# A change to a kernel

A Trainium2 kernel in raw Bass. Each change is traced through the code before it is run; then its result is given, and at the end why.

## The inputs

From the reference program:

~~~python
D_MODEL = 2048
BATCH = 1
SEQ = 256
DEPTH = 1
N_MEM = 256
NORM_EPS = 1e-6
SSD_WIDTH = D_MODEL // 2
SSD_HEAD_DIM = 64
SSD_HEADS = SSD_WIDTH // SSD_HEAD_DIM
SSD_GROUPS = 2
SSD_HEADS_PER_GROUP = SSD_HEADS // SSD_GROUPS
SSD_STATE = 128
SSD_CONV = 4
SSD_CHUNK = 128
SSD_CONV_DIM = SSD_WIDTH + 2 * SSD_GROUPS * SSD_STATE
SSD_IN = SSD_WIDTH + SSD_CONV_DIM + SSD_HEADS
RWKV_WIDTH = D_MODEL - SSD_WIDTH
RWKV_HEAD_DIM = 64
RWKV_HEADS = RWKV_WIDTH // RWKV_HEAD_DIM
RWKV_DECAY_RANK = 96
RWKV_AAA_RANK = 96
RWKV_GATE_RANK = 256
RWKV_IN = 3 * RWKV_WIDTH + RWKV_DECAY_RANK + RWKV_AAA_RANK + RWKV_GATE_RANK
RWKV_LN_EPS = 64e-5
MIX_WIDTH = SSD_WIDTH + RWKV_WIDTH
D_IN = SSD_IN + RWKV_IN
XATTN_HEADS = 4
XATTN_HEAD_DIM = D_MODEL // XATTN_HEADS
D_FF = 4 * D_MODEL
GRID_W = 64
CTX_LEN = 256
D_MIX = D_MODEL
HEAD_DIM = 128
NA_WIDTH = D_MIX // 2
NA_HEADS = NA_WIDTH // HEAD_DIM
NA_KH = 8
NA_KW = 16
FN_WIDTH = D_MIX // 4
FN_GROUPS = 4
HY_ORDER = 2
HY_BANDS = 16
def setup_inputs(seed=0):
    out = dict(first_inputs(seed))
    for name, value in second_inputs(seed + 1).items():
        if name != "x":
            out[name + "_2"] = value
    return out
def setup_inputs(seed=0):
    import zlib
    import numpy as np
    out = dict(_drawn_inputs(seed))
    spreads = {}
    factors = {'norm_mix_g': 2.709,
     'ssd_conv_b': 6.753,
     'ssd_norm_g': 4.999,
     'rwkv_w2': 7.308,
     'rwkv_a0': 4.184,
     'rwkv_k_k': 4.581,
     'rwkv_k_a': 3.123,
     'rwkv_ln_w': 8.0,
     'rwkv_ln_b': 8.0,
     'norm_x_g': 8.0,
     'norm_mem_g': 8.0,
     'norm_ffn_g': 3.398,
     'final_norm_g': 2.852,
     'norm1_g_2': 8.0,
     'norm2_g_2': 21.844,
     'na_rpb_2': 64.0,
     'hy_conv_b_2': 40.078,
     'hy_b1_2': 7.274,
     'hy_b2_2': 8.0,
     'hy_freq_2': 8.0,
     'hy_bias_2': 8.0,
     'mix_norm_g_2': 35.392,
     'ffn_conv_b_2': 24.304,
     'final_norm_g_2': 20.679}
    for name, (base, spread) in spreads.items():
        noise = np.random.default_rng([zlib.crc32(name.encode()), seed]).standard_normal(out[name].shape)
        drawn = base * np.exp(spread * noise) if base else spread * noise
        out[name] = jnp.asarray(drawn.astype(out[name].dtype))
    for name, factor in factors.items():
        out[name] = (out[name] * factor).astype(out[name].dtype)
    return out
~~~

## The kernel

This version passes the check below. Parts that the changes do not touch are left out, as marked.

~~~python
from contextlib import ExitStack
from itertools import accumulate, islice
import concourse.bass as bass
from concourse import mybir
F32 = mybir.dt.float32
F32R = mybir.dt.float32r
ACT = mybir.ActivationFunctionType
ALU = mybir.AluOpType
AX_X = mybir.AxisListType.X
ADD, SUB, MUL, MAX, MIN = ALU.add, ALU.subtract, ALU.mult, ALU.max, ALU.min
P = 128
T = 256
NR = 6
NH = 4
CS = 1024
NA0 = 6
WK = 2
WV = 4
WA = 0.15
RW = 1.25
ROUT = 3.0
NA1 = 9
NA2 = 12
NA3 = 15
NA4 = 22
CN = 512
XSC = 512.0 ** -0.5
NSC = 128.0 ** -0.5
COLS = [("norm_mix_g", 16), ("conv_w", 48), ("conv_b", 12), ("ssd_g", 8), ("ssd_d", 8), ("dt_bias", 1),
        ("a_log", 1), ("mu", 28), ("w0", 8), ("a0", 8), ("k_k", 8), ("k_a", 8), ("r_k", 8), ("ln_w", 8),
        ("ln_b", 8), ("norm_x_g", 16), ("norm_mem_g", 16), ("norm_ffn_g", 16), ("final_g", 16), ("c", 16),
        ("c_ctx", 16), ("ada_b", 96), ("norm1_g", 16), ("norm2_g", 16), ("hy_cw", 36), ("hy_cb", 12),
        ("mix_g", 16), ("ff_cw", 132), ("ff_cb", 44), ("hy_bias", 8), ("final_g2", 16), ("hy_b1", 1),
        ("hy_b2", 1), ("hy_freq", 1), ("one", 1), ("eps6", 1), ("eps64", 1), ("zero", 1)]
MATS = ["ident", "ones", "bones"]
MATS1 = ["cm", "l1", "t1", "t2", "t4", "t8", "t16", "t32", "strict", "incl"]
def offsets(items):
    out, at = {}, 0
    for name, n in items:
        out[name] = at
        at += n
    return out, at
class Count:
    def __init__(self, sem, by):
        self.sem, self.by, self.n, self.points, self.total = sem, by, 0, {}, 0
    def up(self, *points):
        self.n += self.by
        for point in points:
            self.points[point] = self.n
        return self.sem, self.by
    def at(self, *point):
        return self.sem, self.points.get(point[0] if len(point) == 1 else point, self.by)
    def now(self):
        return self.sem, self.n
# ... lines 55 to 70 left out
class Dry:
    def __getattr__(self, name):
        return self
    def __call__(self, *a, **k):
        return self
class Side:
    def __init__(self, *parts):
        self.parts, self.seen, self.due = list(parts), set(), 0.0
    def step(self):
        while self.parts:
# ... lines 81 to 84 left out
            if isinstance(got, str):
                self.seen.add(got)
                return 1.0
            return 1.0 if got is None else got
        return 0.0
    def beside(self, product, every=1.0):
        for weight in product:
            self.due = min(self.due, 0.0) + every * (1.0 if weight is None else weight)
            while self.due > 0 and self.parts:
                self.due -= self.step()
    def upto(self, label):
        while label not in self.seen and self.parts:
            self.step()
# ... lines 98 to 117 left out
def weave(main, extra, per):
    n = 0
    for weight in main:
        yield weight
        n += 1
        if n % per == 0:
            for other in islice(extra, 2):
                yield other
class Ahead:
    def __init__(self, split):
        self.split, self.next = split, 0
    def __call__(self, e, i):
        while self.next <= i:
            self.split(e, self.next)
# ... lines 132 to 134 left out
def build(nc, A_, out):
    top = ExitStack()
    with top:
# ... lines 138 to 143 left out
        def scope(side="left"):
# ... lines 145 to 164 left out
        m1 = {n: M1[:, i * P:(i + 1) * P] for i, n in enumerate(MATS1)}
# ... lines 166 to 229 left out
        mask = {n: M1C[:, i, 0:64] for i, n in enumerate(["eye"] + MATS1[1:])}
# ... lines 231 to 272 left out
        BI = new("bi", [P, 2, 2, T])
# ... lines 274 to 314 left out
        w_in = [landing(f"chunk{i}") for i in range(NR)]
        hi, lo, mm = count("hi"), count("lo"), count("mm")
        ev_a, ev_v = count("evac_act"), count("evac_dve")
        ada = Stage(count, "ada")
        fn, spt, ssd, mem, rw, mx = (Stage(count, n) for n in ("fnorm", "spec", "ssd", "mem", "rwkv", "mix"))
# ... lines 320 to 328 left out
        def chunk(w, k0, k, m, c0, n):
            chunks.append((A_[w][(k0 + k) * P:(k0 + k + m) * P, c0:c0 + n].rearrange("(k p) n -> p k n", p=P), m, n))
            return len(chunks) - 1, k, m
        def plan(name, w, k0, kt, spans, by, together=1):
            PL[name] = []
            for group in [spans[:together]] + [[span] for span in spans[together:]]:
                ck = min(CS // group[0][1], 4)
                ids = [[] for _ in group]
                for (c0, n), mine in zip(group, ids):
                    PL[name].append((len(blocks_made), c0, n, mine))
                    blocks_made.append(by)
                for k in range(0, kt, ck):
                    m = min(ck, kt - k)
                    for (c0, n), mine in zip(group, ids):
                        mine.append(chunk(w, k0, k, m, c0, n))
                        yield
        def in_order(blocks):
            return sorted((i, bi, ci, g, n, k0, m, ids) for bi, (g, c0, n, ids) in enumerate(blocks)
                          for ci, (i, k0, m) in enumerate(ids))
        def cols(a, b, step=CN):
            return [(c, min(step, b - c)) for c in range(a, b, step)]
        def plan_ada(name, a, b):
            PL[name] = []
            for n in range(a, b):
                PL[name].append((n, []))
                for k in range(0, 16, 2):
                    PL[name][-1][1].append(chunk("ada_w_2", 0, k, 2, 512 * n, 512))
# ... lines 356 to 360 left out
        PL = {}
# ... lines 362 to 365 left out
        made(weave(plan("xk", "xattn_wk", 0, 16, cols(0, 2048, 256), "v"), woven, WK))
        made(weave(plan("xv", "xattn_wv", 0, 16, cols(0, 2048, 256), "a"), woven, WV))
# ... lines 368 to 387 left out
        nth = {i: n for n, i in enumerate(halved)}
        upto = list(accumulate(i not in plain for i in range(len(chunks))))
        def reach(i, ahead):
            return min(halved[min(upto[i] - 1 + ahead, len(halved) - 1)], i + NR - 4 + ahead)
# ... lines 392 to 402 left out
        def product_done(e, name):
            e.wait_ge(*mm.at("chunk", final(name)))
# ... lines 405 to 416 left out
        def split_hi(e, i):
            if i not in plain:
                landed(e, i)
                if nth[i] >= NH:
                    e.wait_ge(*mm.at("chunk", halved[nth[i] - NH]))
                e.activation(high(i), view(WRAW[i % NR], i), ACT.Copy).then_inc(*hi.up(i))
        def split_lo(e, i):
            if i not in plain:
                e.wait_ge(*hi.at(i))
                if nth[i] >= NH:
                    e.wait_ge(*mm.at("chunk", halved[nth[i] - NH]))
# ... lines 428 to 430 left out
        def stream(e, split, ahead, blocks, evac=None, post=None, carry=None, per=1, last=None):
            done = []
            t = 0
            for i, bi, ci, g, n, k0, m, ids in in_order(blocks):
                split(e, reach(i, ahead))
                if bi == 0 and carry:
                    carry(e, ci)
                if last and bi == len(blocks) - 1:
                    last(e, ci)
# ... lines 440 to 442 left out
                if i == ids[-1][0]:
                    nt = per * (2 if n == 224 else n // 128)
                    for q in range(nt):
                        if evac:
                            evac(e, g, q, t, "blk" if q == nt - 1 else "part")
                        done.append(t)
                        t += 1
        def gemm_p(e, blocks, pairs, need, starts=None, carry=None):
            for bi, (g, c0, n, ids) in enumerate(blocks):
                at = starts(n) if starts else [128 * j for j in range(n // 128)]
                for ci, (i, k0, m) in enumerate(ids):
                    e.wait_ge(*lo.at(i))
                    if bi == 0:
                        need(e, k0 + m - 1)
                    if k0 == 0:
# ... lines 458 to 460 left out
                    for j, s in enumerate(at):
                        for r, (XH, XL) in enumerate(pairs):
                            q = j * len(pairs) + r
                            o = tile_of(g, q)
                            for kk in range(m):
                                k = k0 + kk
                                last = i == ids[-1][0] and kk == m - 1
# ... lines 468 to 470 left out
                                x = e.matmul(o, w_lo[:, kk, s:s + 128], XH[:, k, :], start=False, stop=last, skip_group_check=True)
                                ends = [("tile", g, t) for t in range(q - q % 2, q + 1)] if last and (q % 2 or q == nt - 1) else []
                                if kk == m - 1 and j == len(at) - 1 and r == len(pairs) - 1:
                                    ends.append(("chunk", i))
                                if ends:
                                    x.then_inc(*mm.up(*ends))
                    if bi == 0 and carry:
                        carry(e, ci)
                    yield
        def gemm_wide_p(e, blocks, X, need, carry=None):
            for i, bi, ci, g, n, k0, m, ids in in_order(blocks):
                e.wait_ge(*lo.at(i))
                if bi == 0:
                    need(e, k0 + m - 1)
                if k0 == 0:
                    banks_free(e, g)
                w_hi, w_lo = high(i), low(i)
                for j in range(n // 128):
                    s = 128 * j
                    for kk in range(m):
                        k = k0 + kk
                        last = i == ids[-1][0] and kk == m - 1
                        e.matmul(both_of(g, j), w_hi[:, kk, s:s + 128], X[:, k, :], start=k == 0, stop=False, skip_group_check=True)
                        x = e.matmul(first_of(g, j), w_lo[:, kk, s:s + 128], X[:, k, 0:T], start=False, stop=last, skip_group_check=True)
                    ends = [("tile", g, j)] if last else []
                    if j == n // 128 - 1:
                        ends.append(("chunk", i))
                    if ends:
                        x.then_inc(*mm.up(*ends))
                if bi == 0 and carry:
                    carry(e, ci)
                yield
        def both_of(g, q):
            return PSUM[:, 2 * (g % 2) + q, :]
        def first_of(g, q):
            return PSUM[:, 2 * (g % 2) + q, 0:T]
        def second_of(g, q):
            return PSUM[:, 2 * (g % 2) + q, T:2 * T]
        def gemm_tok_p(e, blocks, lhs, need):
            for bi, (g, c0, n, ids) in enumerate(blocks):
                for i, k0, m in ids:
                    e.wait_ge(*lo.at(i))
                    if bi == 0:
                        need(e, k0 + m - 1)
                    if k0 == 0:
                        banks_free(e, g)
                    w_hi, w_lo = high(i), low(i)
                    for r, (XH, XL, sl) in enumerate(lhs):
                        o = tok_tile(g, r, n)
                        for kk in range(m):
                            k = k0 + kk
                            last = i == ids[-1][0] and kk == m - 1
                            e.matmul(o, XH[:, k, sl], w_hi[:, kk, 0:n], start=k == 0 and r * n % 512 == 0, stop=False,
                                     skip_group_check=True)
                            e.matmul(o, XL[:, k, sl], w_hi[:, kk, 0:n], start=False, stop=False, skip_group_check=True)
                            x = e.matmul(o, XH[:, k, sl], w_lo[:, kk, 0:n], start=False, stop=last, skip_group_check=True)
                            per = 512 // n
                            ends = [("tile", g, t) for t in range(r - r % per, r + 1)] if last and r % per == per - 1 else []
                            if kk == m - 1 and r == len(lhs) - 1:
                                ends.append(("chunk", i))
                            if ends:
                                x.then_inc(*mm.up(*ends))
                    yield
        def tok_tile(g, r, n):
            return PSUM[:, 2 * (g % 2) + r * n // 512, r * n % 512:r * n % 512 + n]
        def tok_stream(e, split, ahead, blocks, nr, evac=None):
            for bi, (g, c0, n, ids) in enumerate(blocks):
                for i, k0, m in ids:
                    split(e, reach(i, ahead))
                    yield
                if evac:
                    for r in range(nr):
                        evac(e, g, r, bi, n, "blk" if r == nr - 1 else "part")
        def ada_first_g(e):
            e.memset(SF[:, 16:31, :], 0.0).then_inc(*ada.g.up("sf"))
        def ada_first_a(e):
            sf = SF[:, :, :].rearrange("p k m -> p m k")
            e.wait_ge(*d_pk.at("all"))
            e.activation(sf[:, 0, 0:16], cols_of("c", 0, 16), ACT.Silu)
            e.activation(sf[:, 1, 0:16], cols_of("c_ctx", 0, 16), ACT.Silu).then_inc(*ada.a.up("sf"))
        def ada_first_v(e):
            e.wait_ge(*d_mt.at("all"))
            e.reduce_max(CB[:, :], ident.rearrange("p (c r) -> p r c", r=32)[:, 0:2, :], AX_X).then_inc(*ada.v.up("comb"))
        def ada_bank(n):
            return (1 if NA0 <= n < NA2 else 0) + 2 * (n % 2)
        def ada_p(e, name, mo, weight=None):
            def gather(n):
                e.wait_ge(*ada.a.at("mo", n))
                for j in range(4):
                    x = e.matmul(PSUM[:, ada_bank(n), 2 * j:2 * j + 2], mo[:, 128 * j:128 * j + 128], CB[:, :], start=True, stop=True)
                x.then_inc(*ada.p.up(("mod", n)))
            for n, ids in PL[name]:
                for ci, (i, k0, m) in enumerate(ids):
                    if n == 0 and ci == 0:
                        e.wait_ge(*ada.g.at("sf"))
                        e.wait_ge(*ada.a.at("sf"))
                        e.wait_ge(*ada.v.at("comb"))
                    if ci == 0 and n > 1:
                        e.wait_ge(*ada.v.at("mod", n - 2))
                    landed(e, i)
                    if ci % 2:
                        before = ids[ci - 1][0]
                        for k in range(k0 - 2, k0 + 2):
# ... lines 574 to 576 left out
                        ends = [("chunk", before), ("chunk", i)]
                        x.then_inc(*mm.up(*(ends + [("ada", n)] if k0 == 14 else ends)))
# ... lines 579 to 582 left out
        def ada_a(e, name, mo, hi_to, weight=None):
            def gathered(n):
                e.wait_ge(*mm.at("ada", n))
# ... lines 586 to 588 left out
            for n, ids in PL[name]:
                for ci, (i, k0, m) in enumerate(ids):
                    hi_to(e, reach(i, 3))
# ... lines 592 to 595 left out
        def ada_v(e, name, lo_to, weight=None):
# ... lines 597 to 600 left out
            for n, ids in PL[name]:
                for ci, (i, k0, m) in enumerate(ids):
                    lo_to(e, reach(i, 2))
# ... lines 604 to 607 left out
        def ada_g(e, name, weight=None):
            for _, ids in PL[name]:
                for _ in ids:
                    yield weight
        def norm_a(e, s, src, tmp, rs, n_eps, H, gain=None, shift=None, need=None):
# ... lines 613 to 616 left out
            for g in range(1, 4):
                if g > 1:
                    e.wait_ge(*s.g.at("sum", g - 1))
# ... lines 620 to 641 left out
        def norm_g(e, s, tmp):
            yield
            for g in range(1, 4):
# ... lines 645 to 648 left out
                e.tensor_tensor(tmp[:, 0:4, :], tmp[:, 0:4, :], tmp[:, 4:8, :], ADD).then_inc(*s.g.up(("sum", g)))
# ... lines 650 to 657 left out
        def norm_p(e, s, tmp, need=None):
# ... lines 659 to 662 left out
            e.wait_ge(*s.g.at("sum", 3))
# ... lines 664 to 711 left out
        def mem_a(e):
# ... lines 713 to 715 left out
            for g in range(1, 4):
                if g > 1:
                    e.wait_ge(*mem.g.at("sum", g - 1))
# ... lines 719 to 725 left out
        def mem_g(e):
            for g in range(1, 4):
# ... lines 728 to 730 left out
                e.tensor_tensor(TM2[:, 0:4, :], TM2[:, 0:4, :], TM2[:, 4:8, :], ADD).then_inc(*mem.g.up(("sum", g)))
        def mem_p(e):
# ... lines 733 to 735 left out
            e.wait_ge(*mem.g.at("sum", 3))
# ... lines 737 to 749 left out
        def mem_high(e, g):
            e.wait_ge(*mm.at("chunk", PL["in_rwkv"][-1][3][g][0]))
# ... lines 752 to 780 left out
        def spectrum_p(e):
            d = [HD[:, i, :] for i in range(3)]
            yield
            for layer, (wt, rhs) in enumerate(((FW1, ZT[:, :]), (FW2, d[2]))):
# ... lines 785 to 815 left out
        def spectrum_v(e):
            d = [HD[:, i, :] for i in range(3)]
            yield
            for layer, bias in enumerate(("hy_b1", "hy_b2")):
# ... lines 820 to 865 left out
        def ssd_evac_a(e, g, q, t, what):
            e.wait_ge(*mm.at("tile", g, q))
# ... lines 868 to 875 left out
        def rwkv_evac_a(e, g, q, t, what):
            e.wait_ge(*mm.at("tile", g, q))
            e.activation(U(t), tile_of(g, q), ACT.Copy).then_inc(*ev_a.up((what, g), ("rwkv", t)))
        CONV = [8, 9, 10, 11] + list(range(8))
        def ssd_v(e):
            e.wait_ge(*ev_a.at("ssd", 20))
            e.wait_ge(*fills.at("xpad"))
            for n, j in enumerate(CONV):
# ... lines 884 to 974 left out
        def ssd_a(e):
            for n, j in enumerate(CONV):
# ... lines 977 to 1023 left out
        def ssd_p(e):
# ... lines 1025 to 1223 left out
        def half_v(e, hf):
# ... lines 1225 to 1270 left out
            for n, (key, dst, add) in enumerate((("s2", SR[:, 0, :], pairs[0].C[:, T:512]), ("s3", SR[:, 1, :], pairs[1].C[:, 0:T]))):
# ... lines 1272 to 1346 left out
        def half_a(e, hf):
# ... lines 1348 to 1435 left out
        def half_p(e, hf):
# ... lines 1437 to 1516 left out
        def pair_p(e, hf, tq):
# ... lines 1518 to 1539 left out
            def outer(half, terms, chunks_of):
                for n, (left, left_at, right, right_at) in enumerate(terms):
# ... lines 1542 to 1592 left out
            within(b0, t.XT, slot, t.A, natural, natural).then_inc(*rw.p.up(("q", *key)))
            within(b1, t.XT, slot, t.LV, natural, natural).then_inc(*rw.p.up(("w", *key)))
            yield 0.5
            e.wait_ge(*rw.a.at("q", *key))
            e.wait_ge(*rw.v.at("w", *key))
            outer(0, [(t.Q, natural, t.B, natural)], (1 - tq,))
            outer(1, [(t.Q, natural, t.MB, slot)], (0, 1) if tq else (1,)).then_inc(*rw.p.up(("ym", *key)))
            yield 0.5
            e.wait_ge(*rw.v.at("ym", *key))
            outer(0, [(t.B, natural, t.W, natural), (t.K, natural, t.V, natural)], (0, 1)).then_inc(*rw.p.up(("c", *key)))
            outer(1, [(t.W, natural, t.MB, slot), (t.V, natural, t.MK, slot)], (0, 1)).then_inc(*rw.p.up(("y1", *key)))
            yield 0.5
        def stage(u):
            return STG[:, u % 4 // 2, T * (u % 2):T * (u % 2) + T]
        def xk_evac_v(e, g, q, t, what):
            e.wait_ge(*mm.at("tile", g, q))
            if t > 3:
                e.wait_ge(*d_stg[t % 4].at("kx", t - 4))
            e.tensor_tensor(stage(t), tile_of(g, q), RS2, MUL).then_inc(*ev_v.up((what, g), ("kx", t)))
        def xk_store_a(e, t):
            e.wait_ge(*ev_v.at("kx", t))
            e.dma_start(KXD[:, t, :], stage(t)).then_inc(*d_stg[t % 4].up(("kx", t)))
        def xv_evac_a(e, g, r, bi, n, what):
            u = 2 * bi + r
            e.wait_ge(*mm.at("tile", g, r))
            e.wait_ge(*(d_stg[u % 4].at("vx", u - 4) if u > 3 else d_stg[u].at("kx", 12 + u)))
            e.activation(stage(u), tok_tile(g, r, n), ACT.Copy, scale=RC2[:, 2 * r:2 * r + 1]).then_inc(*ev_a.up((what, g)))
            e.wait_ge(*ev_a.now())
            e.dma_start(VXD[:, r, n * bi:n * bi + n], stage(u)).then_inc(*d_stg[u % 4].up(("vx", u), "all"))
        def mixed_of(g):
            return YS[:, 4 * g:4 * g + 4, :] if g < 2 else UU(4 * g - 8, 4 * g - 4)
        def mix_a(e, g):
            if g == 0:
                product_done(e, "xv")
            if g > 1:
                e.wait_ge(*rw.v.at("out", g - 2))
            e.activation(HH[:, 4 * g:4 * g + 4, :], mixed_of(g), ACT.Copy).then_inc(*mx.a.up(("hi", g)))
        def mix_v(e, g):
            e.wait_ge(*mx.a.at("hi", g))
            e.tensor_tensor(HL[:, 4 * g:4 * g + 4, :], mixed_of(g), HH[:, 4 * g:4 * g + 4, :].bitcast(F32), SUB).then_inc(*mx.v.up(("lo", g)))
        def add_v(e, name, g, q, t, what, scale=None):
            e.wait_ge(*mm.at("tile", g, q))
            for n, half in enumerate((second_of(g, q), first_of(g, q))):
                if n:
                    e.wait_ge(*ev_v.now())
                if scale is None:
                    x = e.tensor_tensor(XT[:, t, :], half, XT[:, t, :], ADD)
                else:
                    x = e.scalar_tensor_tensor(XT[:, t, :], half, scale(t), XT[:, t, :], MUL, ADD)
                x.then_inc(*(ev_v.up((what, g), ("x", name, t)) if n else ev_v.up()))
        def squares_a(e, name, t, acc, sq, key, gain=None):
            e.wait_ge(*ev_v.at("x", name, t))
            if t > 2:
                e.wait_ge(*res.g.at(key, name, t - 2))
            e.activation(acc if t == 0 else sq[:, t % 2, :], XT[:, t, :], ACT.Square,
                         scale=1.0 if gain is None else gain(t)).then_inc(*res.a.up((key, name, t)))
        def squares_g(e, name, t, acc, sq, key):
            if t:
                e.wait_ge(*res.a.at(key, name, t))
                if t > 1:
                    e.wait_ge(*res.g.at(key, name, t - 1))
                e.tensor_tensor(acc, acc, sq[:, t % 2, :], ADD).then_inc(*res.g.up((key, name, t)))
        def operand_a(e, name, t, gain):
            e.activation(GH[:, t, :], XT[:, t, :], ACT.Copy, scale=col(gain, t)).then_inc(*res.a.up(("hi", name, t)))
        def operand_v(e, name, t, gain):
            e.wait_ge(*res.a.at("hi", name, t))
# ... lines 1659 to 1722 left out
        def xhead_a(e, hd):
            if hd == 0:
                product_done(e, "out")
# ... lines 1726 to 1752 left out
        def q_evac_a(e, g, q, t, what):
            e.wait_ge(*mm.at("tile", g, q))
# ... lines 1755 to 1763 left out
        def up_evac_a(e, i, g, q, t, what):
            e.wait_ge(*mm.at("tile", g, q))
# ... lines 1766 to 1772 left out
        def up_post_a(e, i, t):
            r = RB[:, t % 4, :]
            if t == 0:
                product_done(e, f"dn{i - 1}" if i else "xo")
# ... lines 1777 to 1819 left out
        def inner_v(e):
# ... lines 1821 to 1833 left out
            product_done(e, "up3")
# ... lines 1835 to 1848 left out
        def k2_evac_a(e, g, q, t, what):
            e.wait_ge(*mm.at("tile", g, q))
            e.activation(K2[:, t // 2, T * (t % 2):T * (t % 2) + T], tile_of(g, q), ACT.Copy).then_inc(*ev_a.up((what, g), "k2"))
        def v2_evac_a(e, g, r, bi, n, what):
            e.wait_ge(*mm.at("tile", g, r))
            e.activation(V2[:, r, n * bi:n * bi + n], tok_tile(g, r, n), ACT.Copy).then_inc(*ev_a.up((what, g), "v2"))
        def q2_evac_a(e, g, q, t, what):
            e.wait_ge(*mm.at("tile", g, q))
            e.activation(QT2[:, t, :], tile_of(g, q), ACT.Copy).then_inc(*ev_a.up((what, g), ("q2", t)))
        def fh_evac_a(e, g, q, t, what):
            e.wait_ge(*mm.at("tile", g, q))
# ... lines 1860 to 1862 left out
        def na_g(e, h):
            if h == 0:
                product_done(e, "v2")
# ... lines 1866 to 2140 left out
        def second_v(e):
            factor_v(e, "out2", RSA[:, 0, :])
            e.wait_ge(*res.v.now())
            product_done(e, "out2")
            yield
            yield from normed_v(e, sn, XT, TMA, RSA[:, 0, :], GH, GL, None, True)
        def gate_evac_a(e, i, g, q, t, what):
            gt = 11 * i + t
            e.wait_ge(*mm.at("tile", g, q))
            before = conv_before(gt)
            if before is None:
# ... lines 2152 to 2165 left out
        def gate_post_v(e, i, t):
# ... lines 2167 to 2171 left out
            if before is not None:
# ... lines 2173 to 2192 left out
        def uu_evac_a(e, i, g, q, t, what):
            gt = 11 * i + t
            e.wait_ge(*mm.at("tile", g, q))
            before = conv_before(gt)
            if before is not None:
                e.wait_ge(*ff2.v.at("lo", before))
            e.activation(UB[:, t % 4, :], second_of(g, q), ACT.Copy).then_inc(*ev_a.up(("u", gt)))
        def uu_post_a(e, i, t):
            gt = 11 * i + t
            if t == 0 and i:
                product_done(e, f"dd{i - 1}")
# ... lines 2204 to 2209 left out
        def sync(e):
            e.dma_start(PK[:, :], A_["pack"]).then_inc(*d_pk.up("all"))
            e.dma_start(MT[:, :], A_["mats"]).then_inc(*d_mt.up("all"))
            for i in range(len(chunks)):
                j = i - NR
                if j in plain:
                    e.wait_ge(*mm.at("chunk", j))
                elif j >= 0:
                    e.wait_ge(*lo.at(j))
                e.dma_start(view(WRAW[i % NR], i), chunks[i][0]).then_inc(*w_in[i % NR].up())
            for j in range(3, 16, 4):
                e.wait_ge(*sn.v.at("final", j))
                e.dma_start(out[:, j - 3:j + 1, :], XT[:, j - 3:j + 1, :]).then_inc(*d_out.up())
            e.wait_ge(*d_out.end())
        def tensor(e):
            e.wait_ge(*d_mt.at("all"))
            side = Side(idle(5), norm_p(e, fn, TM1), spectrum_p(e))
            side.beside(ada_p(e, "ada0", MO0[:, :]))
            side.rest()
            first = lambda e, k: e.wait_ge(*fn.v.at("lo", k // 4))
            e.wait_ge(*ada.v.at("mod", NA0 - 1))
            for _ in gemm_p(e, PL["in_ssd"], [(HH, HL)], first):
                pass
            e.wait_ge(*spt.a.end())
            side = Side(ssd_p(e), idle(1), mem_p(e), idle(12))
            side.beside(gemm_p(e, PL["in_rwkv"], [(HH, HL)], lambda e, k: None, lambda n: [0, 96] if n == 224 else [0, 128]), 1.25)
            side.rest()
            e.wait_ge(*mem.a.end())
            side = Side(half_p(e, 0), half_p(e, 1))
            extra = ada_p(e, "ada1", MO0[:, :], WA)
            side.beside(weave(gemm_p(e, PL["xk"], [(HH, HL)], lambda e, k: e.wait_ge(*mem.v.at("lo", k // 4))), extra, WK), RW)
            side.beside(weave(gemm_tok_p(e, PL["xv"], [(HH, HL, slice(0, 128)), (HH, HL, slice(128, 256))], lambda e, k: None),
                              extra, WV), RW)
            made(extra)
            side.upto("half0")
            e.wait_ge(*ada.v.at("mod", NA2 - 1))
            product = gemm_wide_p(e, PL["out"], HX, lambda e, k: e.wait_ge(*mx.v.at("lo", k // 4)))
            side.beside(part(product, 6), ROUT)
            side.rest()
            e.wait_ge(*rw.a.end())
            made(product)
            side = Side()
            e.wait_ge(*rw.v.end())
            for b in range(4):
                side.beside(gemm_wide_p(e, PL["xq"][2 * b:2 * b + 2], GX, lambda e, k: None if b else e.wait_ge(*res.v.at("lo", "out", k)),
                                        (lambda e, ci: ci == 3 and factor_p(e, "out", ACC[:, :])) if b == 0 else None), 1.4)
                side.parts.append(xhead_p(e, b))
            side.beside(gemm_wide_p(e, PL["xo"][0:2], HX, lambda e, k: e.wait_ge(*xat.v.at("o", 4 * (k // 4) + 3))), 2.0)
            side.rest()
            for _ in gemm_wide_p(e, PL["xo"][2:], HX, lambda e, k: None):
                pass
            side = Side(idle(6), norm_p(e, ctx, TM, lambda e: e.wait_ge(*res.a.at("rt", "xo"))))
            for i in range(4):
                side.beside(gemm_wide_p(e, PL[f"up{i}"], GX, lambda e, k: None if i else e.wait_ge(*res.v.at("lo", "xo", k)),
                                        (lambda e, ci: ci == 3 and factor_p(e, "xo", ACC[:, :])) if i == 0 else None))
                side.beside(gemm_wide_p(e, PL[f"dn{i}"], HX, lambda e, k: e.wait_ge(*ff1.v.at("lo", i, k))))
            side.rest()
            side = Side(inner_p(e))
            last_ends(e, "dn3")
            side.beside(ada_p(e, "ada3", MO1))
            side.rest()
            e.wait_ge(*inn.v.at("lo", 3))
            e.wait_ge(*ctx.v.at("lo", 3))
            e.wait_ge(*ada.v.at("mod", NA3 - 1))
            for _ in gemm_p(e, PL["k2"], [(GH, GL), (CH, CL)], lambda e, k: None):
                pass
            for _ in gemm_tok_p(e, PL["v2"], [(GH, GL, slice(0, 128)), (GH, GL, slice(128, 256)),
                                              (CH, CL, slice(0, 128)), (CH, CL, slice(128, 256))], lambda e, k: None):
# ... lines 2278 to 2297 left out
            side = Side(second_p(e))
            last_ends(e, "out2")
            side.beside(ada_p(e, "ada5", MO3[:, :]))
            side.rest()
            e.wait_ge(*sn.v.at("lo", 3))
            e.wait_ge(*ada.v.at("mod", 23))
            for i in range(4):
                for _ in gemm_wide_p(e, PL[f"ga{i}"], GX, lambda e, k: None):
                    pass
                for _ in gemm_wide_p(e, PL[f"uu{i}"], GX, lambda e, k: None):
                    pass
                for _ in gemm_wide_p(e, PL[f"dd{i}"], FX, lambda e, k: e.wait_ge(*ff2.v.at("lo", 11 * i + k))):
                    pass
            factor_p(e, "dd3", ACA[:, :])
        def vector(e):
            ada_first_v(e)
            lo_to = Ahead(split_lo)
            side = Side(idle(5), norm_v(e, fn, X0, TM1, RS1[:, :], HH, HL, lambda j: col("norm_mix_g", j), None), spectrum_v(e))
            side.beside(ada_v(e, "ada0", lo_to))
            side.rest()
            for _ in stream(e, lo_to, 2, PL["in_ssd"]):
                pass
            fn.ended(e)
            spt.ended(e)
            side = Side(ssd_v(e), then(ssd.ended, e), mem_v(e), mixing_v(e, 0, 12))
            side.beside(stream(e, lo_to, 2, PL["in_rwkv"], last=lambda e, ci: ci and mem_low(e, ci - 1)), 1.25)
            mem_low(e, 3)
            side.rest()
            made(mixing_v(e, 12, 14))
            mem.ended(e)
            side = Side(half_v(e, 0), half_v(e, 1))
            extra = ada_v(e, "ada1", lo_to, WA)
            side.beside(weave(stream(e, lo_to, 2, PL["xk"], xk_evac_v), extra, WK), RW)
            side.beside(weave(tok_stream(e, lo_to, 2, PL["xv"], 2), extra, WV), RW)
            made(extra)
            side.upto("half0")
            for g in range(3):
                mix_v(e, g)
            product = stream(e, lo_to, 2, PL["out"], lambda e, g, q, t, what: add_v(e, "out", g, q, t, what),
                             lambda e, t: operand_v(e, "out", t, "norm_x_g"))
            side.beside(part(product, 6), ROUT)
            side.rest()
            mix_v(e, 3)
            rw.ended(e)
            e.wait_ge(*d_xt.at("all"))
            made(product)
            def out_carry(e, ci):
                if ci < 2:
                    operand_v(e, "out", 14 + ci, "norm_x_g")
                if ci == 3:
                    factor_v(e, "out", RS[:, 0, :])
            side = Side()
            for b in range(4):
                side.beside(stream(e, lo_to, 2, PL["xq"][2 * b:2 * b + 2], lambda e, g, q, t, what: q_evac_v(e, g, q, 4 * b + t, what),
                                   None, out_carry if b == 0 else None), 1.4)
                side.parts.append(xhead_v(e, b))
            side.beside(stream(e, lo_to, 2, PL["xo"][0:2], lambda e, g, q, t, what: add_v(e, "xo", g, q, t, what)), 2.0)
            side.rest()
            product_done(e, "xq")
            def xo_first(e, ci):
                if ci < 4:
                    operand_v(e, "xo", ci, "norm_ffn_g")
            for _ in stream(e, lo_to, 2, PL["xo"][2:], lambda e, g, q, t, what: add_v(e, "xo", g, q, 4 + t, what),
                            lambda e, t: operand_v(e, "xo", 4 + t, "norm_ffn_g"), xo_first):
                pass
            def xo_carry(e, ci):
                if ci < 2:
                    operand_v(e, "xo", 14 + ci, "norm_ffn_g")
                if ci == 3:
                    factor_v(e, "xo", RS[:, 0, :])
            side = Side(idle(6), norm_v(e, ctx, CX, TM, RS[:, 1, :], CH, CL, lambda j: GS[:, 0, j:j + 1],
                                        lambda j: MOD[:, j, 1:2], None, ctx_gains_v))
            for i in range(4):
                side.beside(stream(e, lo_to, 2, PL[f"up{i}"], lambda e, g, q, t, what: up_evac_v(e, i, g, q, t, what),
                                   lambda e, t: up_post_v(e, i, t), xo_carry if i == 0 else None))
                side.beside(stream(e, lo_to, 2, PL[f"dn{i}"], lambda e, g, q, t, what: add_v(e, f"dn{i}", g, q, t, what), None,
# ... lines 2374 to 2376 left out
            side.beside(ada_v(e, "ada3", lo_to))
            side.rest()
            for _ in stream(e, lo_to, 2, PL["k2"]):
                pass
            for _ in tok_stream(e, lo_to, 2, PL["v2"], 4):
                pass
            side = Side()
            for b in range(2):
                side.beside(stream(e, lo_to, 2, PL["q2"][b:b + 1]), 1.7)
                side.parts += [na_v(e, h) for h in range(4 * b, 4 * b + 4)]
            side.beside(stream(e, lo_to, 2, PL["fh"]), 1.7)
# ... lines 2388 to 2394 left out
            side.beside(ada_v(e, "ada4", lo_to))
# ... lines 2396 to 2399 left out
            for _ in stream(e, lo_to, 2, PL["out2"],
# ... lines 2401 to 2403 left out
            side.beside(ada_v(e, "ada5", lo_to))
            side.rest()
            for i in range(4):
                for _ in stream(e, lo_to, 2, PL[f"ga{i}"], lambda e, g, q, t, what: gate_evac_v(e, i, g, q, t, what),
                                lambda e, t: gate_post_v(e, i, t)):
                    pass
                for _ in stream(e, lo_to, 2, PL[f"uu{i}"], lambda e, g, q, t, what: uu_evac_v(e, i, g, q, t, what),
                                lambda e, t: uu_post_v(e, i, t), lambda e, ci: ci < 1 and gate_post_v(e, i, 10)):
                    pass
                for _ in stream(e, lo_to, 2, PL[f"dd{i}"],
                                lambda e, g, q, t, what: add_v(e, f"dd{i}", g, q, t, what, lambda t: MOD[:, 80 + t, 0:1]), None,
                                lambda e, ci: ci < 1 and uu_post_v(e, i, 10)):
                    pass
            factor_v(e, "dd3", RSA[:, 0, :])
            e.wait_ge(*res.v.now())
            for j in range(16):
                x = e.scalar_tensor_tensor(XT[:, j, :], XT[:, j, :], col("final_g2", j), RSA[:, 0, :], MUL, MUL)
                if j % 4 == 3:
                    x.then_inc(*sn.v.up(("final", j)))
        def scalar(e):
            ada_first_a(e)
            hi_to = Ahead(split_hi)
            side = Side(idle(5), norm_a(e, fn, X0, TM1, RS1[:, :], "eps6", HH, None, None, lambda e: e.wait_ge(*d_x0.at("all"))),
                        spectrum_a(e))
            side.beside(ada_a(e, "ada0", MO0[:, :], hi_to))
            side.rest()
            fn.ended(e)
            spt.ended(e)
            e.wait_ge(*d_spec.at("all"))
            for _ in stream(e, hi_to, 3, PL["in_ssd"], ssd_evac_a):
                pass
            side = Side(ssd_a(e), then(ssd.ended, e), mem_a(e), idle(12))
            e.wait_ge(*fills.at("zpad"))
            side.beside(stream(e, hi_to, 3, PL["in_rwkv"], rwkv_evac_a, last=lambda e, ci: ci and mem_high(e, ci - 1)), 1.25)
            mem_high(e, 3)
            side.rest()
            mixing_a(e)
            mem.ended(e)
            side = Side(half_a(e, 0), half_a(e, 1))
            extra = ada_a(e, "ada1", MO0[:, :], hi_to, WA)
            side.beside(weave(stream(e, hi_to, 3, PL["xk"], None, xk_store_a), extra, WK), RW)
            xk_store_a(e, 14)
            xk_store_a(e, 15)
            side.beside(weave(tok_stream(e, hi_to, 3, PL["xv"], 2, xv_evac_a), extra, WV), RW)
            made(extra)
            side.upto("half0")
            for g in range(3):
                mix_a(e, g)
            product = stream(e, hi_to, 3, PL["out"], None, lambda e, t: next_a(e, "out", t, "norm_x_g"))
            side.beside(part(product, 6), ROUT)
            side.rest()
            mix_a(e, 3)
            rw.ended(e)
            made(product)
            def out_carry(e, ci):
                if ci < 2:
                    next_a(e, "out", 14 + ci, "norm_x_g")
                if ci == 3:
                    factor_a(e, "out", RS[:, 0, :])
            side = Side()
            for b in range(4):
                side.beside(stream(e, hi_to, 3, PL["xq"][2 * b:2 * b + 2], lambda e, g, q, t, what: q_evac_a(e, g, q, 4 * b + t, what),
                                   None, out_carry if b == 0 else None), 1.4)
                side.parts.append(xhead_a(e, b))
            side.beside(stream(e, hi_to, 3, PL["xo"][0:2]), 2.0)
            side.rest()
            product_done(e, "xq")
            for _ in stream(e, hi_to, 3, PL["xo"][2:], None, lambda e, t: next_a(e, "xo", 4 + t, "norm_ffn_g"),
                            lambda e, ci: ci < 4 and next_a(e, "xo", ci, "norm_ffn_g")):
                pass
            def xo_carry(e, ci):
                if ci < 2:
                    next_a(e, "xo", 14 + ci, "norm_ffn_g")
                if ci == 3:
                    factor_a(e, "xo", RS[:, 0, :])
            side = Side(idle(6), norm_a(e, ctx, CX, TM, RS[:, 1, :], "eps6", CH, lambda j: GS[:, 0, j:j + 1],
                                        lambda j: MOD[:, j, 1:2], lambda e: e.wait_ge(*d_cx.at("all"))))
            for i in range(4):
                side.beside(stream(e, hi_to, 3, PL[f"up{i}"], lambda e, g, q, t, what: up_evac_a(e, i, g, q, t, what), lambda e, t: up_post_a(e, i, t), xo_carry if i == 0 else None))
                side.beside(stream(e, hi_to, 3, PL[f"dn{i}"], None, (lambda e, t: both_squares_a(e, t)) if i == 3 else None,
                                   lambda e, ci: ci < 2 and up_post_a(e, i, 14 + ci)))
# ... lines 2485 to 2489 left out
            side.beside(ada_a(e, "ada3", MO1, hi_to))
            side.rest()
            inn.ended(e)
            product_done(e, "ada3")
            for _ in stream(e, hi_to, 3, PL["k2"], k2_evac_a, None, None, 2):
                pass
            for _ in tok_stream(e, hi_to, 3, PL["v2"], 4, v2_evac_a):
                pass
            side = Side()
            for b in range(2):
                side.beside(stream(e, hi_to, 3, PL["q2"][b:b + 1], lambda e, g, q, t, what: q2_evac_a(e, g, q, 4 * b + t, what)), 1.7)
                side.parts += [na_a(e, h) for h in range(4 * b, 4 * b + 4)]
            side.beside(stream(e, hi_to, 3, PL["fh"], fh_evac_a), 1.7)
# ... lines 2503 to 2508 left out
            product_done(e, "fh")
            side = Side(alternate(rest(), hyena_a(e)), merged_a(e, 12, 16, 512))
            side.beside(ada_a(e, "ada4", MO2[:, :], hi_to))
# ... lines 2512 to 2515 left out
            for _ in stream(e, hi_to, 3, PL["out2"], None, lambda e, t: squares_a(e, "out2", t, ACA[:, :], SQA, "acc")):
# ... lines 2517 to 2521 left out
            side.beside(ada_a(e, "ada5", MO3[:, :], hi_to))
            side.rest()
            for i in range(4):
                for _ in stream(e, hi_to, 3, PL[f"ga{i}"], lambda e, g, q, t, what: gate_evac_a(e, i, g, q, t, what),
                                lambda e, t: gate_post_a(e, i, t)):
                    pass
                for _ in stream(e, hi_to, 3, PL[f"uu{i}"], lambda e, g, q, t, what: uu_evac_a(e, i, g, q, t, what), lambda e, t: uu_post_a(e, i, t),
                                lambda e, ci: ci < 1 and gate_post_a(e, i, 10)):
                    pass
                for _ in stream(e, hi_to, 3, PL[f"dd{i}"], None,
# ... lines 2532 to 2537 left out
        def gpsimd(e):
# ... lines 2539 to 2564 left out
            e.dma_start(VX[:, :, :], VXD).then_inc(*d_kx.up("all"))
            for t in range(16):
                squares_g(e, "out", t, ACC[:, :], SQ2, "acc")
            for t in range(16):
                squares_g(e, "xo", t, ACC[:, :], SQ2, "acc")
            xat.ended(e)
            e.dma_start(CX[:, :, :], A_["ctx"]).then_inc(*d_cx.up("all"))
            for _ in norm_g(e, ctx, TM):
                pass
            for t in range(16):
                both_squares_g(e, t)
            inn.ended(e)
            product_done(e, "ada3")
            e.memset(HY[:, :, 0:1], 0.0).then_inc(*fills.up())
            e.memset(HY[:, :, T + 1:T + 2], 0.0).then_inc(*fills.up("hpad"))
            for h in range(8):
                for _ in na_g(e, h):
                    pass
            nat.ended(e)
            e.dma_start(DF[:, :, :, :].rearrange("p a b t -> p (a b t)"), A_["dft"]).then_inc(*d_df.up("all"))
            e.dma_start(FC[:, :], A_["fft"]).then_inc(*d_fc.up("all"))
            load_spec(e, 0)
            for _ in hyena_g(e):
                pass
            mgd.ended(e)
            hyn.ended(e)
            fou.ended(e)
            e.memset(GP[:, :, 0:1], 0.0).then_inc(*fills.up())
            e.memset(GP[:, :, T + 1:T + 2], 0.0).then_inc(*fills.up("gpad"))
            for t in range(16):
                squares_g(e, "out2", t, ACA[:, :], SQA, "acc")
            for t in range(16):
                squares_g(e, "dd3", t, ACA[:, :], SQA, "acc")
        for program in (sync, tensor, vector, scalar, gpsimd):
            program(Dry())
        for c in counts:
            c.restart()
        with nc.Block() as block:
            @block.sync
            def _(e):
                sync(e)
            @block.tensor
            def _(e):
                tensor(e)
            @block.vector
            def _(e):
                vector(e)
            @block.scalar
            def _(e):
                scalar(e)
            @block.gpsimd
            def _(e):
                gpsimd(e)
def _layout(inp):
    import numpy as np
    f = np.float32
    a = {k: np.asarray(v) for k, v in inp.items()}
    def cols(v, n=None):
        v = np.asarray(v).reshape(-1)
        return np.ascontiguousarray(v.reshape(-1, 128).T)
    def padded(v):
        o = np.zeros((128, 1), f)
        v = np.asarray(v).reshape(-1)
        o[:v.size, 0] = v
        return o
    def tiles(v):
# ... lines 2631 to 2716 left out
~~~

## The check

Each version is built for the chip and then run in the instruction-level simulator with its race detector on. The run must end, and the outputs must be finite and agree with the reference within bounds. A version can fail by a data race, a semaphore race, a deadlock, NaN or inf, wrong values, a read of memory that it has not written, or a refusal by the build. The simulator fills memory that was never written with NaN and refuses most reads of bytes that still belong to an earlier tile.

## Change 1, to the kernel above

~~~diff
--- before.py
+++ after.py
@@ -2595,6 +2595,8 @@
                 squares_g(e, "out2", t, ACA[:, :], SQA, "acc")
             for t in range(16):
                 squares_g(e, "dd3", t, ACA[:, :], SQA, "acc")
+        for nm,gg in (('half0 v',half_v(Dry(),0)),('half1 v',half_v(Dry(),1)),('half0 p',half_p(Dry(),0)),('half1 p',half_p(Dry(),1)),('half1 a',half_a(Dry(),1)),('ssd v',ssd_v(Dry())),('ssd p',ssd_p(Dry())),('ssd a',ssd_a(Dry()))):
+            print(nm,sum(1.0 if x is None or isinstance(x,str) else x for x in gg))
         for program in (sync, tensor, vector, scalar, gpsimd):
             program(Dry())
         for c in counts:
~~~

### Trace

1. The diff has one hunk, two lines inserted just before `for program in (sync, tensor, vector, scalar, gpsimd): program(Dry())`. It builds eight generators, `half_v` (0, 1), `half_p` (0, 1), `half_a` (1), `ssd_v`, `ssd_p` and `ssd_a`, each on a fresh `Dry()`. It exhausts each inside `sum(...)` and prints the total weight. It names no buffer, bank or shape. Through the bodies it touches the Python state of the counters `rw.*`, `ssd.*`, and the `at` lookups on `ev_a`, `fills` and others.

2. Does the hunk emit an instruction? `Dry.__getattr__` returns `self` and `Dry.__call__` returns `self`. So `e.matmul(...)`, `e.wait_ge(...)` and `.then_inc(...)` reach no engine. In the printed lines, such as `ssd_v` and `pair_p`, every instruction goes through `e` or a helper. The lines also stand outside `with nc.Block() as block`. The five queues gain no neighbours, and no SBUF or PSUM byte is added.

3. Can the calls raise in Python? `ssd_v` opens with `e.wait_ge(*ev_a.at("ssd", 20))`. At this moment `ev_a.points` is empty, and `at` returns `self.points.get(..., self.by)`, which gives `by` in place of a `KeyError`. The same holds for `rw.a.at("q", *key)` in `pair_p`, since `rw.a` is filled only when `half1 a` runs, fifth in the tuple and only for `hf` 1. A missing key yields the default.

4. Are the eight objects iterable, with summable items? Each is passed to `Side(...)` in the programs, for example `Side(half_v(e, 0), half_v(e, 1))` and `Side(ssd_p(e), idle(1), ...)`. `Side.step` handles a `str`, `None` or a number: `return 1.0 if got is None else got`. The new expression maps the same three cases, and `pair_p` yields `0.5`. The names are defined above the insertion point. The line of `step` that draws the item is left out.

5. What do the counters hold afterwards? The arguments of `.then_inc(*rw.p.up(...))` are evaluated even on `Dry`. `up` does `self.n += self.by` and `self.points[point] = self.n`. Let V be the number of `rw.v.up` calls across `half_v` 0 and 1. After the hunk `rw.v.n` is V·by. `rw.p.n` is likewise advanced by both halves, `rw.a.n` by half 1 only, and `ssd.v`, `ssd.p`, `ssd.a` by one full pass each.

6. Does anything clear `n` before the measuring pass? The next line is `program(Dry())`. The only `c.restart()` printed comes after that loop. So the measuring pass starts from the advanced values. So the measuring pass's first `rw.v.up` records (V+1)·by, and a middle one k records (V+k)·by.

7. What survives into the real pass? The body of `restart` is left out (lines 55 to 70), but the printed code constrains it. The real pass emits `sync`, `tensor`, `vector`, `scalar`, `gpsimd` in that order. `sync` waits on `mm.at("chunk", j)` and `lo.at(j)` before `tensor` or `vector` has been emitted. Those values can come only from the measuring pass, so `points` must survive `restart`. The real semaphores count only real increments, and a second round of `up` overwrites `points`, so `n` must restart from 0.

8. Which waits read a stale point? A point rewritten earlier in the real pass is correct again: `vector` waiting on `rw.p` reads values refreshed when `tensor` was emitted. A wait on a program emitted later reads the measuring-pass value. In `pair_p`, emitted in `tensor`, `e.wait_ge(*rw.v.at("w", *key))` then asks for (V+k)·by with k ≥ 1. With M the increments of `mixing_v`, which `vector` runs before the halves, this point has k > M, while the hardware semaphore behind `rw.v` receives V + M increments in the whole run and tops out at (V+M)·by. The wait cannot be met on any schedule. The calls from `half_p` to `pair_p` and the `rw.v.up(("w", ...))` line are left out, but `half_v` is the only rwkv program the printed `vector` runs for the halves, and `mix_a` waits on `rw.v.at("out", g - 2)`.

9. Remaining places. `rw.a.at("q", *key)` in `tensor` is shifted by the half 1 count A1. For early keys of half 0 it waits too long and may close a cycle, and for the last keys it exceeds the total. `e.wait_ge(*rw.a.end())` and `e.wait_ge(*rw.v.end())` use a total whose computation is left out. The `ssd` counters are doubled in the same way and `ssd_p` runs earlier in `tensor`, beside `in_rwkv`, but its waits are left out. All shifts are upward, so no wait passes early and no access loses its ordering before the stall.

10. Weighing. The inserted lines should run and print without error, so a build refusal is unlikely. The change shifts only thresholds, so a race here would need a wait that passes early, and step 9 finds only later or unreachable thresholds. The certain fault is TensorE waiting on a value above the semaphore's final count, probably first in `ssd_p` and at the latest in `pair_p`. The other engines then stall on `mm` and on the `p` counters. The forecast is a deadlock.

Verdict before the run: it deadlocks (chance of passing: 4 in 100).

### Result

The version deadlocked.

~~~text
DeadlockException: Deadlock detected!
simulate(): machine quiescent with 10 timeline(s) still parked — deadlock:
  Core 0: DVE waits for ACT, ACT waits for DVE.
  Core 0: DVE is stuck at I-24213 (TensorScalarPtr, kernel.py:887): s_ssd_act (Sem125) is 2 and must be >= 32. ACT I-30193 (Activation, kernel.py:978) would add 1, but ACT is stuck at it; 28 more instructions would add to it. What has yet to be added would bring it only to 31.
  Core 0: ACT is stuck at I-30193 (Activation, kernel.py:978): s_ssd_dve (Sem124) is 8 and must be >= 12. DVE I-24213 (TensorScalarPtr, kernel.py:887) would add 1, but DVE is stuck at it; 85 more instructions would add to it.
  Core 0: PL is stuck at I-35084 (EventSemaphore, just before kernel.py:2552): s_ssd_pe (Sem123) is 0 and must be >= 36. PE I-3903 (Matmult, kernel.py:1034) would add 1, but comes 222 instructions after I-3672, where PE is stuck; 17 more instructions would add to it. What has yet to be added would bring it only to 18.
  Core 0: SP is stuck at I-253 (DMACopy, kernel.py:2219): s_lo (Sem107) is 48 and must be >= 49. DVE I-24222 (TensorTensor, kernel.py:428) would add 1, but comes 5 instructions after I-24213, where DVE is stuck; 867 
~~~

## Trying a fix

Steps 5 to 8 found it. DVE needs `s_ssd_act` 32 of a possible 31, so that threshold is 31 + 1; Pool needs `s_ssd_pe` 36, twice its 18. The repair must restart every counter after the printed sums, before the measuring pass.

~~~diff
--- before.py
+++ after.py
@@ -2598,4 +2598,6 @@
         for nm,gg in (('half0 v',half_v(Dry(),0)),('half1 v',half_v(Dry(),1)),('half0 p',half_p(Dry(),0)),('half1 p',half_p(Dry(),1)),('half1 a',half_a(Dry(),1)),('ssd v',ssd_v(Dry())),('ssd p',ssd_p(Dry())),('ssd a',ssd_a(Dry()))):
             print(nm,sum(1.0 if x is None or isinstance(x,str) else x for x in gg))
+        for c in counts:
+            c.restart()
         for program in (sync, tensor, vector, scalar, gpsimd):
             program(Dry())
~~~

The measuring pass starts from zero again and overwrites the points, so the `ssd` and `rw` thresholds return to those of the passing kernel, and the second restart sets the totals from that pass alone. The sums are still printed. The risk is the left-out body of `restart`: it likely replaces `total`, but one that adds to it would make the `end()` waits unreachable. The generators already run twice, so other state is unlikely to matter. A pass is expected. Chance of passing: 95 in 100.

The patched version passed the check.

The pass confirms that restarting before the measuring pass cures the fault and brings every later threshold back within reach; the patched version was not run on a chip. It keeps the printed sums, adds no order between engines and gives up no overlap. The forecast that the second restart sets the totals "from that pass alone" guessed at the left-out body of `restart`; the pass is consistent with it but does not prove it. The try's "must restart every counter" is too strict, since dropping the two inserted lines would also give back the kernel that passed. The printed lines show no other place to mend.

## Why change 1 failed

The rule comes from the code. A wait on a program emitted later takes its value from the measuring pass, so the counters must enter that pass at 0. Before the change they did: no printed call of `up` came between their creation and that pass.

A chip would hang too (not run): the Trainium skill, Debugging Trainium Hangs, names unsatisfiable semaphore waits as a cause.

The trace in hindsight. Steps 6 and 8 decided it: shifted points, read by programs emitted earlier.

Step 10 calls certain what the message does not show. It says "The certain fault is TensorE waiting", but the wait shown to be out of reach inside the reported cycle is DVE's on ACT. PE's own wait is not printed, so its part stays open. "stall on `mm` and on the `p` counters" fits PL, but DVE stalls on `s_ssd_act`, ACT on `s_ssd_dve` and SP on `s_lo`.

Step 7 inferred the effect of the left-out `restart`, and both runs agree with it. The `rw` waits of steps 8 and 9 rested on left-out lines, and the message names none. Step 9's shift of the `ssd` counters is borne out by DVE's wait, though the waits of `ssd_p` stay unprinted. The wait of PL likely settles the totals as doubled.

To carry over. When a kernel takes its semaphore thresholds from a dry pass, check any added dry call of its generators, a diagnostic print included, for counter updates hidden in the arguments of `then_inc`. Check also that a reset stands between that call and the measuring pass.
